# A change to a kernel

A Trainium2 kernel in Tile. Each change is traced through the code before it is run; then its result is given, and at the end why.

## The inputs

From the reference program:

~~~python
D_MODEL = 2048
BATCH = 1
SEQ = 256
DEPTH = 1
A_HEADS = 16
A_KV_HEADS = 4
A_HEAD_DIM = 64
A_GROUP = A_HEADS // A_KV_HEADS
WINDOW = 128
A_BLOCK = 128
A_Q_WIDTH = A_HEADS * A_HEAD_DIM
A_KV_WIDTH = A_KV_HEADS * A_HEAD_DIM
N_BUCKETS = 32
MAX_DISTANCE = 128
B_HEADS = 4
B_KEY_DIM = 128
B_VAL_DIM = 256
B_QK_WIDTH = B_HEADS * B_KEY_DIM
B_V_WIDTH = B_HEADS * B_VAL_DIM
B_GATE_RANK = 16
B_GATE_TAU = 16.0
B_CHUNK = 64
D_FF = -(-(8 * D_MODEL) // (3 * 256)) * 256
EPS = 1e-6
NEG_INF = -1e30
IN_SPLITS = (A_Q_WIDTH, A_KV_WIDTH, A_KV_WIDTH,
             B_QK_WIDTH, B_QK_WIDTH, B_V_WIDTH, B_GATE_RANK, B_V_WIDTH,
             D_MODEL, D_MODEL)
IN_WIDTH = sum(IN_SPLITS)
CHUNK = 64
Q_BLOCK = 128
ROPE_THETA = 500000.0
N_MEM = 256
MLA_HEADS = 8
MLA_NOPE = 128
MLA_ROPE = 64
MLA_V = 128
MLA_Q_LORA = 512
MLA_KV_LORA = 256
DSA_HEADS = 8
DSA_HEAD_DIM = 128
DSA_ROT = DSA_HEAD_DIM // 4
IDX_HEADS = 16
IDX_DIM = 64
IDX_ROT = IDX_DIM // 4
TOPK_MAX = 256
X_HEADS = 4
def setup_inputs(seed=0):
    out = dict(first_inputs(seed))
    for name, value in second_inputs(seed + 1).items():
        if name != "x":
            out[name + "_2"] = value
    return out
def setup_inputs(seed=0):
    import zlib
    import numpy as np
    out = dict(_drawn_inputs(seed))
    spreads = {}
    factors = {'sinks': 4.952,
     'gla_norm_g': 3.458,
     'g_cq_2': 8.0,
     'g_ckv_2': 8.0,
     'g_cross_2': 8.0,
     'g_mem_2': 8.0,
     'g_mlp_2': 9.563,
     'g_final_2': 7.934}
    for name, (base, spread) in spreads.items():
        noise = np.random.default_rng([zlib.crc32(name.encode()), seed]).standard_normal(out[name].shape)
        drawn = base * np.exp(spread * noise) if base else spread * noise
        out[name] = __import__('jax').numpy.asarray(drawn.astype(out[name].dtype))
    for name, factor in factors.items():
        out[name] = (out[name] * factor).astype(out[name].dtype)
    return out
~~~

## The kernel

This version passes the check below. Parts that the changes do not touch are left out, as marked.

~~~python
from contextlib import ExitStack
import concourse.bass as bass
import concourse.tile as tile
from concourse import mybir
from concourse._compat import with_exitstack
F32 = mybir.dt.float32
F32R = mybir.dt.float32r
I32 = mybir.dt.int32
AF = mybir.ActivationFunctionType
ALU = mybir.AluOpType
AX = mybir.AxisListType
P = 128
S = 256
D = 2048
# ... lines 15 to 25 stand in the diff
PI_LIM = 3.1415925
EVEN_FIRST = (0, 2, 1, 3)
class Act:
    def __init__(self, h, l):
        self.pages = [t for _, _, t in h + l]
        self.h, self.l = h, l
    @staticmethod
    def part(parts, k, n):
        for k0, m, t in parts:
            if k0 <= k and k + n <= k0 + m:
                return t[:, k - k0 : k - k0 + n]
        raise IndexError(k)
    def hi(self, k, n=1):
# ... lines 39 to 47 stand in the diff
    tc: tile.TileContext,
    x, norm_mix_g, w_in, sinks, rel_bias, w_gate_up, b_gate, gla_norm_g, w_proj_a, w_proj_b,
    w_out, norm_ffn_g, w_ffn_gate, w_ffn_up, w_ffn_down, norm_final_g, mem_2, positions_2,
    g_mix_2, w_in_2, g_cq_2, g_ckv_2, w_qb_2, w_kvb_2, w_out_2, g_cross_2, g_mem_2, w_q_cross_2,
    w_k_cross_2, w_v_cross_2, w_o_cross_2, g_mlp_2, w_up_2, w_down_2, g_final_2,
    consts, consts_b, out,
):
    nc = tc.nc
    PS = bass.MemoryType.PSUM
    cst = ctx.enter_context(tc.tile_pool(name="cst", bufs=1))
    pages = ctx.enter_context(tc.tile_pool(name="pages", bufs=1))
    bits = ctx.enter_context(tc.tile_pool(name="bits", bufs=1))
    halves = ctx.enter_context(tc.tile_pool(name="halves", bufs=1))
# ... lines 61 to 68 stand in the diff
    free_h = [f"Q{i}" for i in range(NHALF)]
    free_b = [f"B{i}" for i in range(NBIT)]
    low = [NPAGE, NHALF, NBIT]
# ... lines 72 to 78 stand in the diff
        low[:] = [min(a, len(b)) for a, b in zip(low, (free_p, free_h, free_b))]
# ... lines 80 to 96 stand in the diff
            while k < kt:
                n = min(8, kt - k)
                if n <= 4 or not free_p:
                    n = min(n, 4)
                    got.append((k, n, half(f"{nm}{k}", [P, n, S], F32R)))
                else:
                    got.append((k, n, page(f"{nm}{k}", [P, n, S], F32R)))
                k += n
            return got
# ... lines 106 to 113 stand in the diff
    def later(lag, fn):
        pending.append([lag, fn])
    pending = []
    def dense(W, c0, cn, kts, act, jobs, k_off=0, ka=0, src=None, pool=None, first=True, last=True, hold=None, groups=None, evac=None):
        hold = {} if hold is None else hold
        k0 = 0
        for kn in groups or [KG] * (kts // KG):
            if src is None:
                r0 = (k_off + k0) * P
# ... lines 123 to 131 stand in the diff
                for i in range(kn):
                    k = k0 + i
                    end = last and k == kts - 1
                    def three(dst, bk, tok, cols, tr):
                        xh, xl = a.hi(ka + k)[:, 0], a.lo(ka + k)[:, 0]
                        if tok is not None:
                            xh, xl = xh[:, tok], xl[:, tok]
                        wh, wl = hi[:, i, cols], lo[:, i, cols]
                        for j, (u, v) in enumerate(((xh, wh), (xh, wl), (xl, wh)) if not tr else ((xh, wh), (xl, wh), (xh, wl))):
                            st = bk not in seen
                            seen.add(bk)
                            nc.tensor.matmul(
                                dst, lhsT=v if tr else u, rhs=u if tr else v,
                                start=st, stop=end and j == 2, skip_group_check=True,
                            )
                    for kind, off, n, b in jobs:
                        if kind == "N":
                            for t in range(2):
                                if b is None:
# ... lines 151 to 153 left out
                                three(dst, bk, slice(t * P, (t + 1) * P), slice(off, off + n), False)
                        else:
                            for f in range(n // P):
                                g = f if b is None else 2 * b + f
                                dst = acc[:, g // 2, (g % 2) * S : (g % 2 + 1) * S]
                                three(dst, g // 2, None, slice(off + f * P, off + (f + 1) * P), True)
            prog.append(("U", Unit(s, kn, cn, mm, pool is not None and (k0 // KG) % 2 == pool)))
            k0 += kn
# ... lines 162 to 167 stand in the diff
    def sched(u, *steps):
        for gap, fn in steps:
            u += gap
            after.setdefault(int(u), []).append(fn)
        return u
# ... lines 173 to 188 stand in the diff
                else:
                    h = wspl.tile([P, KG, 512], F32R, tag="whi", name="whi")
                    l = wspl.tile([P, KG, 512], F32R, tag="wlo", name="wlo")
                hv = h[:, : u.kn, : u.cn]
# ... lines 193 to 211 stand in the diff
            i += 1
            for p in list(pending):
                p[0] -= 1
                if p[0] <= 0:
                    pending.remove(p)
                    p[1]()
        assert not after and not pending
    def hilo(src, hi, lo, scale=None):
        if scale is None:
            nc.scalar.activation(out=hi, in_=src, func=AF.Copy)
            nc.vector.tensor_sub(out=lo, in0=src, in1=hi.bitcast(F32))
        else:
            nc.scalar.activation(out=hi, in_=src, func=AF.Copy, scale=scale)
            nc.vector.scalar_tensor_tensor(out=lo, in0=src, scalar=scale, in1=hi.bitcast(F32), op0=ALU.mult, op1=ALU.subtract)
    def to_act(src, dst, k, gain=None):
        if gain is None:
            pt = bank("pt", [P, 2, S])
            for a in range(2):
                for t in range(2):
                    nc.tensor.transpose(pt[:, a, t * P : (t + 1) * P], src(t, k + a), ident)
            hilo(pt, dst.hi(k, 2), dst.lo(k, 2))
            return
        for a in range(2):
            pt = bank("pt", [P, S])
# ... lines 236 to 241 stand in the diff
            for t in range(2):
                nc.tensor.transpose(pt[:, a, t * P : (t + 1) * P], src(t, a), ident)
        nc.scalar.activation(out=dst, in_=pt, func=AF.Copy)
    def square_sum(src, acc, n=512):
        j = junk.tile([P, 512], F32, tag="junk", name="junk")
        nc.scalar.activation(out=j[:, :n], in_=src, func=AF.Square, accum_out=acc)
    def rstd(ss, n, dst):
        shape = list(ss.shape)
        v = small("var", shape)
        nc.vector.tensor_scalar(out=v, in0=ss, scalar1=1.0 / n, scalar2=EPS, op0=ALU.mult, op1=ALU.add)
        nc.gpsimd.tensor_tensor(out=dst, in0=v, in1=mhalf[:, : shape[1]], op=ALU.pow)
    def bcast_a(r, scale=1.0):
        dg = bit("dg", [P, 2, P])
        for t in range(2):
            nc.vector.tensor_scalar(out=dg[:, t], in0=ident, scalar1=r[:, t : t + 1], scalar2=scale, op0=ALU.mult, op1=ALU.mult)
        diags.append(dg)
    def bcast_b(dst):
        dg = diags.pop(0)
        pb = bank("pb", [P, S])
        nc.tensor.matmul(pb, lhsT=ones, rhs=dg.rearrange("p t f -> p (t f)"), start=True, stop=True)
        nc.vector.tensor_copy(dst, pb)
        free(dg)
    diags = []
    def scaled(acc, r, dst, n=512):
        nc.scalar.activation(out=dst[:, 0], in_=acc[:, 0, :n], func=AF.Copy, scale=r[:, 0:1])
# ... lines 267 to 273 stand in the diff
    lmat, umat = con[:, 2 * P : 3 * P], con[:, 3 * P : 4 * P]
    ind = con[:, 4 * P : 4 * P + 2]
    invf = con[:, 4 * P + 2 : 4 * P + 58]
    gr = cst.tile([16, P], F32, name="gr")
    gains = cst.tile([P, 102], F32, name="gains")
# ... lines 279 to 282 left out
    st = cst.tile([P, 64], F32, name="st")
    G_MIX, G_FFN, G_MIX2, G_CROSS, G_MEM, G_MLP, G_CQ, G_CKV = 0, 16, 32, 48, 64, 80, 96, 100
    glist = [(norm_mix_g, 16), (norm_ffn_g, 16), (g_mix_2, 16), (g_cross_2, 16), (g_mem_2, 16), (g_mlp_2, 16), (g_cq_2, 4), (g_ckv_2, 2)]
    env = {}
    w1, w2 = w_in[0], w_in_2[0]
    def start(load, split):
        xs = [half(f"x{c}", [P, 2, 512]) for c in range(4)]
# ... lines 290 to 336 left out
        def fn():
            if c == 0:
                env["ssx"] = small("ssx", [P, 2, 4])
            for t in range(2):
                square_sum(env["xs"][c][:, t], env["ssx"][:, t, c : c + 1])
            free(env["xs"][c])
# ... lines 343 to 349 left out
    def attn(nh, nk, score, pv_lhs, out_hi, out_lo, add=None, sink=None, mask=False, parity=False, per=None, order=(0, 1, 2, 3)):
        h = {}
        per = per or 512 // nk
        def a1():
            s = half("p", [P, nh, nk])
            nm = small("nm", [P, nh])
            den = small("den", [P, nh])
            bks = []
            for j0 in range(0, nh, per):
                ps = bank("sc", [P, per, nk])
# ... lines 360 to 363 left out
                if add is not None:
                    nc.vector.tensor_tensor(out=s[:, j0 : j0 + per], in0=ps, in1=add(j0, per), op=ALU.add)
                    src = s[:, j0 : j0 + per]
                else:
                    src = ps
# ... lines 369 to 383 left out
        def a2():
            s = h["p"]
            pT = half("pT", [P, nk // P, nh, P])
            for c in range(nk // P):
                pt = bank("ptr", [P, nh, P])
# ... lines 389 to 428 left out
        def fn(acc):
            if j == 0:
                env["qaT"] = page("qaT", [P, 8, S])
            for b in range(2):
                nc.vector.scalar_tensor_tensor(
                    out=env["qaT"][:, j * 4 + 2 * b : j * 4 + 2 * b + 2], in0=acc[:, b].rearrange("p (f s) -> p f s", f=2),
                    scalar=0.125, in1=env["Rb"][:, None, :].to_broadcast([P, 2, S]), op0=ALU.mult, op1=ALU.mult)
            if j == 1:
                free(env["Rb"])
# ... lines 438 to 461 left out
    def win_attn(g, b):
# ... lines 463 to 469 left out
        def add(j0, n):
            h = (4 * g + j0 // 2) % 8
            return env["bt"][g // 2][:, h : h + 3 : 2, :nk]
        def pv_lhs(c, j):
            return env["varev"][:, 1 - c if b else 0, g * 64 : (g + 1) * 64]
        tok = slice(b * P, (b + 1) * P)
        return attn(
            4, nk, score, pv_lhs, lambda: env["yaT"].hi(2 * g, 2)[:, :, tok], lambda: env["yaT"].lo(2 * g, 2)[:, :, tok],
            add=add, sink=(sinkb[:, 0, 4 * g : 4 * g + 4], sinkb[:, 1, 4 * g : 4 * g + 4]), parity=True, per=2)
# ... lines 479 to 481 left out
        def fn(acc):
            if name not in env:
                env[name] = get()
            scaled(acc, env["r"], env[name][:, :, off : off + n], n)
        return fn
    def evac_vb(j):
        def fn(acc):
            if j == 0:
                env["vb"] = page("vb", [P, 2, 1024])
            o, n = [(0, 348), (348, 346), (694, 330)][j]
            scaled(acc, env["r"], env["vb"][:, :, o : o + n], n)
            if j == 2:
                gl = small("gl", [P, 2, 16])
                for t in range(2):
                    nc.vector.tensor_scalar_mul(out=gl[:, t], in0=acc[:, t, 330:346], scalar1=env["r"][:, t : t + 1])
                env["gl"] = gl
# ... lines 498 to 554 left out
        def fn():
            if h0 == 0:
                env["qdT"] = half("qdT", [P, 4, S])
                env["kdT"] = half("kdT", [P, 4, S])
            to_T(lambda t, a: env["qb"][:, t, (h0 + a) * P : (h0 + a + 1) * P], env["qdT"][:, h0 : h0 + 2])
            to_T(lambda t, a: env["kdec"][:, t, (h0 + a) * P : (h0 + a + 1) * P], env["kdT"][:, h0 : h0 + 2])
            if h0 == 2:
                free(env["qb"], env["kdec"])
        return fn
    def gla_att():
        at = half("attT", [P, 2, 4, P])
        nc.vector.memset(at, 0.0)
        for t in range(2):
            pa = bank("pa", [P, 4, P])
            tok = slice(t * P, (t + 1) * P)
# ... lines 570 to 574 left out
    def gla_state(h):
        def fn():
# ... lines 577 to 582 left out
            for n in range(3):
                r0 = (n % 2) * 64
# ... lines 585 to 592 left out
    def gla_out(h):
        def fn():
# ... lines 595 to 599 left out
            for t in range(2):
                nc.tensor.matmul(po[:, t], lhsT=env["attT"][:, t, h], rhs=vb[:, t, hv], start=True, stop=False, skip_group_check=True)
                for n in (2 * t, 2 * t + 1):
                    if n:
                        r0 = (n % 2) * 64
# ... lines 605 to 614 left out
    def gla_silu(t):
        def fn():
# ... lines 617 to 619 left out
            for c in range(2):
                cs = slice(c * 512, (c + 1) * 512)
                sg = half("sgo", [P, 512])
# ... lines 623 to 636 left out
        def fn():
            if k == 0:
                env["ybT"] = new_act("ybT", 8)
            to_act(lambda t, kk: env["vb"][:, t, kk * P : (kk + 1) * P], env["ybT"], k)
            if k == 6:
                free(env["vb"])
        return fn
    def evac_ga(j):
        def fn(acc):
            if j == 0:
                env["mg"] = [page("mg0", [P, D]), page("mg1", [P, D])]
            for t in range(2):
                nc.scalar.activation(out=env["mg"][t][:, j * 512 : (j + 1) * 512], in_=acc[:, t], func=AF.Sigmoid, scale=env["r"][:, t : t + 1])
        return fn
    def evac_pa(j):
        def fn(acc):
            for t in range(2):
                m = env["mg"][t][:, j * 512 : (j + 1) * 512]
                nc.vector.tensor_tensor(out=m, in0=m, in1=acc[:, t], op=ALU.mult)
        return fn
    def evac_gb(j):
        def fn(acc):
            env["sgb"] = half("sgb", [P, 2, 512])
            for t in range(2):
                nc.scalar.activation(out=env["sgb"][:, t], in_=acc[:, t], func=AF.Sigmoid, scale=env["r"][:, t : t + 1])
        return fn
    def evac_pb(j):
        def fn(acc):
# ... lines 665 to 667 left out
            for t in range(2):
                m = mg[t][:, j * 512 : (j + 1) * 512]
                nc.vector.tensor_tensor(out=sgb[:, t], in0=sgb[:, t], in1=acc[:, t], op=ALU.mult)
                nc.vector.tensor_tensor(out=m, in0=m, in1=sgb[:, t], op=ALU.add)
# ... lines 672 to 674 left out
            def tr(k, lastk):
                def g():
                    to_act(lambda t, kk: mg[t][:, kk * P : (kk + 1) * P], env["mT"], k)
                    if lastk:
                        free(*mg)
                return g
# ... lines 681 to 692 stand in the diff
                for t in range(2):
                    make(j, t, acc, h[t][:, j * 512 : (j + 1) * 512])
                for t in range(2):
# ... lines 696 to 702 stand in the diff
        s2 = small("s2", [P, 2])
        nc.vector.reduce_sum(out=s2, in_=env[ssname], axis=AX.X)
        rstd(s2, D, st[:, col : col + 2])
        return st[:, col : col + 2]
    def load_x(j):
        def fn():
            xr = half("xr", [P, 2, 512])
            nc.gpsimd.dma_start(xr, x[0, :, j * 512 : (j + 1) * 512].rearrange("(t p) f -> p t f", p=P))
            env[f"xr{j}"] = xr
        return fn
    def make_h1(j, t, acc, dst):
        xr = env[f"xr{j}"]
# ... lines 715 to 746 stand in the diff
            for t in range(2):
                d = env["h"][t][:, j * 512 : (j + 1) * 512]
                nc.vector.tensor_tensor(out=d, in0=d, in1=acc[:, t], op=ALU.add)
            if j == 3:
                free(env["ffT"])
        return fn
    def make_h2(j, t, acc, dst):
        nc.vector.tensor_tensor(out=dst, in0=dst, in1=acc[:, t], op=ALU.add)
# ... lines 755 to 757 left out
        nc.vector.tensor_tensor(out=dst, in0=dst, in1=env["gf"][:, j * 512 : (j + 1) * 512], op=ALU.mult)
        if j == 3 and t == 1:
            free(env["gf"], env["ffT"])
    res_h2 = residual("u2T", G_MIX2, "ssx2", make_h2)
    def load_gf():
        env["gf"] = page("gf", [P, D])
# ... lines 764 to 782 left out
    def rope_table(i):
        def fn():
            ang = env["ang"]
            kk = small("kk", [P, 2, 56])
# ... lines 787 to 812 left out
        def fn(acc):
            if j == 0:
                r_two()
                env["ck"] = page("ck", [P, 2, 832])
            scaled(acc, env["r"], env["ck"][:, :, j * 416 : (j + 1) * 416], 416)
# ... lines 818 to 835 left out
        def fn():
            ck = env["ck"]
            if i == 0:
                env["cqT"] = new_act("cqT", 4)
                env["ckvT"] = new_act("ckvT", 2)
            if i < 2:
                to_act(lambda t, kk: ck[:, t, kk * P : (kk + 1) * P], env["cqT"], 2 * i, G_CQ)
            else:
                to_act(lambda t, kk: ck[:, t, 512 + kk * P : 512 + (kk + 1) * P], env["ckvT"], 0, G_CKV)
# ... lines 845 to 852 left out
    def krope_b():
        kr2 = env["kr2"]
        env["krT"] = bit("krT", [P, S])
        pt = bank("ptk", [P, S])
# ... lines 857 to 861 left out
        def fn(acc):
            if j == 0:
                env[name] = page(name, [P, 8, S])
            for b in range(2):
                nc.vector.tensor_tensor(
                    out=env[name][:, j * 4 + 2 * b : j * 4 + 2 * b + 2], in0=acc[:, b].rearrange("p (f s) -> p f s", f=2),
                    in1=env[Rn][:, None, :].to_broadcast([P, 2, S]), op=ALU.mult)
# ... lines 869 to 876 left out
        def fn():
            to_T(lambda t, a: env["qr"][:, t, (2 * i + a) * P : (2 * i + a + 1) * P], env["qrT"][:, 2 * i : 2 * i + 2])
            if i == 1:
                free(env["qr"])
        return fn
    def evac_mv(j):
        def fn(acc):
            if j == 0:
                env["mv"] = page("mv", [P, 2, 1024])
            scaled(acc, st[:, 30:32], env["mv"][:, :, j * 512 : (j + 1) * 512])
            if j == 1:
                free(env["cqT"], env["ckvT"], env["Rq"], env["Rkv"])
        return fn
    def mla_attn(g, qt):
        nk = P * (qt + 1)
        tok = slice(qt * P, (qt + 1) * P)
# ... lines 893 to 909 left out
        def fn(acc):
            if j == 0:
                env["qi"] = page("qi", [P, 2, 1024])
                env["kiw"] = half("kiw", [P, 2, 144])
            if j < 2:
                scaled(acc, env["r"], env["qi"][:, :, j * 368 : (j + 1) * 368], 368)
            else:
                scaled(acc, env["r"], env["qi"][:, :, 736:1024], 288)
                for t in range(2):
                    nc.vector.tensor_scalar_mul(out=env["kiw"][:, t, 64:144], in0=acc[:, t, 288:368], scalar1=env["r"][:, t : t + 1])
# ... lines 920 to 928 left out
    def idx_k():
        kiw = env["kiw"]
        env["kiT"] = bit("kiT", [P, S])
        pt = bank("pti", [P, S])
# ... lines 933 to 937 left out
        def fn():
            if i == 0:
                env["qiT"] = page("qiT", [P, 8, S])
            to_T(lambda t, a: env["qi"][:, t, (2 * i + a) * P : (2 * i + a + 1) * P], env["qiT"][:, 2 * i : 2 * i + 2])
            if i == 3:
                free(env["qi"])
        return fn
    def idx_score(qt, h0):
        nk = P * (qt + 1)
        per = 512 // nk
        def fn():
            if h0 == 0:
                env["isc"] = bit("isc", [P, S])
            tok = slice(qt * P, (qt + 1) * P)
            for par in range(2):
                ps = bank("psi", [P, per, nk])
# ... lines 954 to 989 left out
        def fn(acc):
            env[f"vd{j}"] = half("vd", [P, 2, 512])
            scaled(acc, env["r"], env[f"vd{j}"])
        return fn
    def evac_qk(name, j, sc):
        def fn(acc):
# ... lines 996 to 1003 left out
            def tr(i):
                def g():
                    to_T(lambda t, a: t_[:, t, (2 * i + a) * P : (2 * i + a + 1) * P], env[f"{name}{j}"][:, 2 * i : 2 * i + 2])
                    if i == 1:
                        free(t_)
                return g
# ... lines 1010 to 1013 left out
    def dsa_attn(g, qt):
        nk = P * (qt + 1)
        tok = slice(qt * P, (qt + 1) * P)
        def score(j, dst):
            nc.tensor.matmul(dst, lhsT=env[f"qd{g}"][:, j, tok], rhs=env[f"kd{g}"][:, j, :nk], start=True, stop=True)
        def add(j0, n):
            return env["sel"][:, qt, :nk][:, None, :].to_broadcast([P, n, nk])
# ... lines 1021 to 1032 left out
        def fn():
            if c == 0:
                env["ssm"] = cst.tile([P, 2, 4], F32, name="ssm")
                env["memT"] = new_act("memT", 16)
            m = half("mem", [P, 2, 512])
            nc.gpsimd.dma_start(m, mem_2[0, :, c * 512 : (c + 1) * 512].rearrange("(t p) f -> p t f", p=P))
            env[f"mem{c}"] = m
# ... lines 1040 to 1053 left out
        def fn(acc):
            env[name] = half(name, [P, 4, S])
            for b in range(2):
                nc.vector.tensor_tensor(
                    out=env[name][:, 2 * b : 2 * b + 2], in0=acc[:, b].rearrange("p (f s) -> p f s", f=2),
                    in1=env[Rn][:, None, :].to_broadcast([P, 2, S]), op=ALU.mult)
# ... lines 1060 to 1064 left out
        def fn():
            env[name] = bit(name, [P, S])
            bcast_b(env[name])
        return fn
    def evac_vx(i):
        def fn(acc):
            if i == 0:
                env["vx"] = half("vx", [P, 2, 512])
                env["xoT"] = new_act("xoT", 4)
            scaled(acc, st[:, 40:42], env["vx"][:, :, i * 256 : (i + 1) * 256], 256)
            if i == 1:
                free(env["memT"])
        return fn
    def cross_attn(qt):
        tok = slice(qt * P, (qt + 1) * P)
# ... lines 1080 to 1083 left out
    def cross_pv(h0, get):
        def fn():
# ... lines 1086 to 1092 left out
            hilo(po, env["xoT"].hi(h0, 2), env["xoT"].lo(h0, 2))
# ... lines 1094 to 1096 left out
    def make_x4(j, t, acc, dst):
        nc.vector.tensor_tensor(out=dst, in0=dst, in1=acc[:, t], op=ALU.add)
    res_x4 = residual("x4T", G_MLP, "ssx4", make_x4)
    def evac_wide(j, first):
        def fn(acc):
            if first:
                env["r"] = rnorm("ssx4", 48)
            if j == 0:
                env["ffT"] = new_act("ffT", 16)
            u = half("u", [P, 2, 512])
# ... lines 1107 to 1113 stand in the diff
        env["gfin"] = page("gfin", [P, D])
        row_bc(env["gfin"], g_final_2.rearrange("(o d) -> o d", o=1))
    def last_sums(j, t, acc):
        if "ssx5" not in env:
            env["ssx5"] = small("ssx5", [P, 2, 4])
        cs = slice(j * 512, (j + 1) * 512)
        d = env["h"][t][:, cs]
        nc.vector.tensor_tensor(out=d, in0=d, in1=acc[:, t], op=ALU.add)
        square_sum(d, env["ssx5"][:, t, j : j + 1])
    def evac_last(j):
        def fn(acc):
            for t in range(2):
                last_sums(j, t, acc)
            if j < 2:
                last_gain(j)
        return fn
    def last_gain(j):
        cs = slice(j * 512, (j + 1) * 512)
        for t in range(2):
            d = env["h"][t][:, cs]
            nc.gpsimd.tensor_tensor(out=d, in0=d, in1=env["gfin"][:, cs], op=ALU.mult)
    def last_chunk():
        W, c0, hold, kept = w_down_2[0], 1536, {}, []
        def mm_half(t, k0, hi, lo):
            acc, a, tok = hold[t], env["ffT"], slice(t * P, (t + 1) * P)
            for i in range(KG):
                xh, xl = a.hi(k0 + i)[:, 0, tok], a.lo(k0 + i)[:, 0, tok]
                for j, (u, v) in enumerate(((xh, hi[:, i]), (xh, lo[:, i]), (xl, hi[:, i]))):
                    nc.tensor.matmul(acc[:, t], lhsT=u, rhs=v, start=k0 + i == 0 and j == 0, stop=k0 + i == 15 and j == 2)
        for k0 in range(0, 16, KG):
# ... lines 1144 to 1154 stand in the diff
            for t in range(2):
                last_sums(3, t, hold[t])
                if t == 0:
                    for k0, hi, lo in kept:
                        mm_half(1, k0, hi, lo)
# ... lines 1160 to 1162 left out
                r = st[:, 52 + t : 53 + t]
                rstd(s2, D, r)
                nc.vector.tensor_tensor(out=h[:, c0:], in0=h[:, c0:], in1=env["gfin"][:, c0:], op=ALU.mult)
                for c in range(4):
                    d = h[:, c * 512 : (c + 1) * 512]
                    if c % 2:
                        nc.scalar.activation(out=d, in_=d, func=AF.Copy, scale=r)
# ... lines 1170 to 1172 left out
        F(finish)
    full = [("N", 0, 512, None)]
    fullT = [("T", 0, 512, None)]
    A = lambda n: (lambda: env[n])
    def attention(u, gap, items, d2=4, d3=2):
# ... lines 1178 to 1196 left out
    for j, (o, n) in enumerate([(2560, 348), (2908, 346), (3254, 346)]):
        dense(w1, o, n, 16, A("uT"), [("N", 0, n, None)], evac=evac_vb(j))
    u = sched(
        U(), (1, gla_gate), (2, gla_log), (4, gla_decay), (1, gla_exp(0)), (2, gla_exp(1)), (3, gla_tr(0)), (1, gla_tr(2)), (3, gla_att))
    for j in range(2):
        dense(w1, 3600 + 512 * j, 512, 16, A("uT"), full, evac=evac_to("og", lambda: page("og", [P, 2, 1024]), 512, 512 * j))
    for h in range(4):
        u = sched(u, (2, gla_state(h)), (3, gla_out(h)))
    u = sched(max(u, U()), (2, gla_silu(0)), (2, gla_silu(1)), (3, gla_yT(0)), (1, gla_yT(2)), (1, gla_yT(4)), (1, gla_yT(6)))
    for j in range(4):
        dense(w1, 4624 + 512 * j, 512, 16, A("uT"), full, evac=evac_ga(j))
        dense(w_proj_a[0], 512 * j, 512, 8, A("yaT"), full, evac=evac_pa(j))
    assert u < U()
    F(lambda: free(env["yaT"]))
    for j in range(4):
        dense(w1, 6672 + 512 * j, 512, 16, A("uT"), full, evac=evac_gb(j))
        dense(w_proj_b[0], 512 * j, 512, 8, A("ybT"), full, evac=evac_pb(j))
    for j in range(4):
        sched(U() - 3, (0, load_x(j)))
# ... lines 1216 to 1229 stand in the diff
    for j in range(2):
        dense(w2, 416 * j, 416, 16, A("u2T"), [("N", 0, 416, None)], evac=evac_ck(j))
    sched(U(), (1, ck_stats), (3, ck_R), (1, ck_tr(0)), (1, ck_tr(1)), (1, ck_tr(2)), (1, krope_a), (4, krope_b))
    for j in range(3):
        dense(w2, 3904 + 368 * j, 368, 16, A("u2T"), [("N", 0, 368, None)], evac=evac_qi(j))
    qbv = w_qb_2[0].rearrange("(k p) (h c) -> k p h c", p=P, c=192)
    kvv = w_kvb_2[0].rearrange("(k p) (h c) -> k p h c", p=P, c=256)
    sched(U(), (2, q_rope), (4, q_rope_tr(0)), (1, q_rope_tr(1)))
    sched(U(), (0, idx_rope), (4, idx_k), (1, idx_tr(0)), (1, idx_tr(1)), (1, idx_tr(2)), (1, idx_tr(3)))
    dense(None, 0, 512, 4, A("cqT"), full, src=heads(qbv, 0, 8, 128, 192), evac=evac_qr)
    for j in range(2):
        dense(None, 0, 512, 4, A("cqT"), fullT, src=heads(qbv, 4 * j, 4, 0, 128), evac=evac_T("qnT", j, "Rq"))
    for j in range(2):
        dense(None, 0, 512, 2, A("ckvT"), fullT, src=heads(kvv, 4 * j, 4, 0, 128), evac=evac_T("knT", j, "Rkv"))
    for j in range(2):
        dense(None, 0, 512, 2, A("ckvT"), full, src=heads(kvv, 4 * j, 4, 128, 256), evac=evac_mv(j))
    u = attention(U() + 1, 2.5, [mla_attn(g, qt) for g in range(2) for qt in range(2)])
# ... lines 1247 to 1279 left out
    c0, c1 = cross_attn(0), cross_attn(1)
# ... lines 1281 to 1307 left out
_OUTS = [((1, 256, 2048), "float32")]
# ... lines 1309 to 1331 left out
def kernel(**inputs):
# ... lines 1333 to 1341 left out
    for name, a in given.items():
        arrays[f"in_{name}_dram"] = a
        args.append(nc.dram_tensor(f"in_{name}_dram", a.shape, _mybir.dt.from_np(a.dtype), kind="ExternalInput").ap())
    for i, (shape, dtype) in enumerate(_OUTS):
        dt = _mybir.dt.from_np(_np.dtype(dtype))
        args.append(nc.dram_tensor(f"out_{i}_dram", shape, dt, kind="ExternalOutput").ap())
# ... lines 1348 to 1350 left out
    got = tuple(r.results[0][f"out_{i}_dram"] for i in range(len(_OUTS)))
    return got[0]
~~~

## The check

Each version is built for the chip and then run in the instruction-level simulator with its race detector on. The run must end, and the outputs must be finite and agree with the reference within bounds. A version can fail by a data race, a semaphore race, a deadlock, NaN or inf, wrong values, a read of memory that it has not written, or a refusal by the build. The simulator fills memory that was never written with NaN and refuses most reads of bytes that still belong to an earlier tile. Tile gives a tile its slot at its first write; tiles of one tag take their slots in the order in which the code first writes them, while other ready work may be reordered; a deadlock over slots is found when the kernel is built.

## Change 1, to the kernel above

~~~diff
--- before.py
+++ after.py
@@ -15,11 +15,11 @@
 EPS = 1e-6
 NEG = -1e30
 KG = 2
-LEAD = 3
+LEAD = 4
 RAWB = 6
 NPAGE = 12
-NHALF = 8
-NBIT = 8
+NHALF = 6
+NBIT = 5
 TWO_PI = 6.283185307179586
 TWO_PI_PARTS = (6.0, 0.28125, 253 / 2**17, TWO_PI - 6.28125 - 253 / 2**17)
 MAGIC = 12582912.0
@@ -39,9 +39,34 @@
         return self.part(self.h, k, n)
     def lo(self, k, n=1):
         return self.part(self.l, k, n)
+class Sums:
+    def __init__(self, kinds, new):
+        self.kinds, self.pages, self.at, last = kinds, [], [], None
+        for i, kind in enumerate(kinds):
+            if kind == "S":
+                t = new(f"sum{i}")
+                self.pages.append(t)
+                self.at.append((t, 0, 4))
+            elif last is None:
+                last = new(f"sum{i}")
+                self.pages.append(last)
+                self.at.append((last, 0, 2))
+            else:
+                self.at.append((last, 4, 2))
+                last = None
+    def parts(self, p):
+        t, o, n = self.at[p]
+        return t[:, o : o + n], t[:, o + n : o + 2 * n]
+class Acc:
+    def __init__(self, tiles):
+        self.tiles = tiles
+    def __getitem__(self, key):
+        return self.tiles[key[1]][(key[0], *(key[2:] or (slice(None),)))]
+class Quad:
+    pass
 class Unit:
-    def __init__(self, src, kn, cn, mm, pool=False, keep=False):
-        self.src, self.kn, self.cn, self.mm, self.pool, self.keep = src, kn, cn, mm, pool, keep
+    def __init__(self, src, kn, cn, mm, pool=False, keep=False, quad=None, part=None):
+        self.src, self.kn, self.cn, self.mm, self.pool, self.keep, self.quad, self.part = src, kn, cn, mm, pool, keep, quad, part
 @with_exitstack
 def kernel_body(
     ctx: ExitStack,
@@ -61,8 +86,8 @@
     wraw = ctx.enter_context(tc.tile_pool(name="wraw", bufs=RAWB))
     wspl = ctx.enter_context(tc.tile_pool(name="wspl", bufs=LEAD + 1))
     sm = ctx.enter_context(tc.tile_pool(name="sm", bufs=4))
-    psa = ctx.enter_context(tc.tile_pool(name="psa", bufs=2, space=PS))
-    pss = ctx.enter_context(tc.tile_pool(name="pss", bufs=4, space=PS))
+    wsum = ctx.enter_context(tc.tile_pool(name="wsum", bufs=2))
+    psum = ctx.enter_context(tc.tile_pool(name="psum", bufs=1, space=PS))
     dram = ctx.enter_context(tc.tile_pool(name="dram", bufs=1, space=bass.MemoryType.DRAM))
     ctx.enter_context(tc.manual_schedule())
     free_p = [f"P{i}" for i in range(NPAGE)]
@@ -72,7 +97,7 @@
     owner = {}
     def take(lst, pool, name, shape, dt):
         if not lst:
-            raise RuntimeError(f"no room for {name}: {sorted((v[1], v[3]) for v in owner.values())}")
+            raise RuntimeError(f"no room for {name}: {sorted((str(v[1]), v[3]) for v in owner.values())}")
         tag = lst.pop(0)
         t = pool.tile(shape, dt, tag=tag, name=name)
         owner[id(t)] = (lst, tag, t, name)
@@ -80,17 +105,43 @@
         return t
     def page(name, shape, dt=F32):
         return take(free_p, pages, name, shape, dt)
+    split_pages = []
     def half(name, shape, dt=F32):
-        return take(free_h, halves, name, shape, dt) if free_h else page(name, shape, dt)
+        if free_h:
+            return take(free_h, halves, name, shape, dt)
+        for sp in split_pages:
+            if sp["free"]:
+                break
+        else:
+            sp = {"page": page(name, [P, 2, 1024]), "free": [0, 1]}
+            split_pages.append(sp)
+        i, n = sp["free"].pop(0), 1
+        for m in shape[1:]:
+            n *= m
+        v = sp["page"][:, i, :n]
+        if dt is not F32:
+            v = v.bitcast(dt)
+        if len(shape) > 2:
+            names = "abcde"[: len(shape) - 1]
+            v = v.rearrange(f"p ({' '.join(names)}) -> p {' '.join(names)}", **dict(zip(names, shape[1:])))
+        v = v[: shape[0]]
+        owner[id(v)] = (sp, i, v, name)
+        return v
     def bit(name, shape, dt=F32):
         return take(free_b, bits, name, shape, dt)
     def free(*ts):
         for t in ts:
-            if isinstance(t, Act):
+            if isinstance(t, (Act, Sums)):
                 free(*t.pages)
             else:
                 lst, tag = owner.pop(id(t))[:2]
-                lst.append(tag)
+                if isinstance(lst, dict):
+                    lst["free"].append(tag)
+                    if len(lst["free"]) == 2:
+                        split_pages.remove(lst)
+                        free(lst["page"])
+                else:
+                    lst.append(tag)
     def new_act(name, kt):
         def parts(nm):
             got, k = [], 0
@@ -106,8 +157,20 @@
         return Act(parts(name + "h"), parts(name + "l"))
     def small(name, shape, dt=F32):
         return sm.tile(shape, dt, tag="s" + str(shape[1:]), name=name)
+    rot, pair = [4, 5, 6, 7], [0]
     def bank(name, shape):
-        return pss.tile(shape, F32, tag="ps", name=name)
+        rot.append(rot.pop(0))
+        return psum.tile(shape, F32, tag=f"b{rot[-1]}", name=name)
+    def new_acc():
+        if len(rot) == 1:
+            rot[:], pair[0] = [4, 5, 6, 7], 0
+        b = 2 * pair[0]
+        pair[0] = 1 - pair[0]
+        return Acc([psum.tile([P, 512], F32, tag=f"b{b + i}", name="acc") for i in range(2)])
+    def new_seven():
+        rot[:] = [7]
+        at = {1: 0, 3: 1, 5: 4, 7: 5, 6: 6, 4: 2, 2: 3}
+        return {i: psum.tile([P, 512], F32, tag=f"b{b}", name="acc") for i, b in at.items()}
     prog = []
     def F(fn):
         prog.append(("F", fn))
@@ -123,9 +186,10 @@
                 s = [(lambda r, kn=kn: r[:, :kn, :cn], W[r0 : r0 + kn * P, c0 : c0 + cn].rearrange("(k p) f -> p k f", p=P))]
             else:
                 s = src(k0, kn)
+            s = [s]
             def mm(hi, lo, k0=k0, kn=kn):
                 if k0 == 0 and first:
-                    hold["acc"] = psa.tile([P, 2, 512], F32, tag="acc", name="acc")
+                    hold["acc"] = new_acc()
                     hold["seen"] = set()
                 acc, seen = hold["acc"], hold["seen"]
                 a = act()
@@ -162,6 +226,79 @@
         if last and evac is not None:
             F(lambda: evac(hold["acc"]))
         return hold
+    def dense2(Wa, ca, Wb, cb, kts, act, sums, kinds, evac):
+        n, hold, last_s = kts // 2, {}, max(i for i, k in enumerate(kinds) if k == "S")
+        assert kinds[0] == "S" and kinds[n - 1] == "C"
+        def blk(W, c, k, m=1):
+            return W[k * P : (k + m) * P, c : c + 512].rearrange("(k p) f -> p k f", p=P)
+        def three(i, a, w, stop=False):
+            g = hold["g"][i]
+            st = i not in hold["seen"]
+            hold["seen"].add(i)
+            for j, (u, v) in enumerate(((a[0], w[0]), (a[0], w[1]), (a[1], w[0]))):
+                nc.tensor.matmul(g, lhsT=u, rhs=v, start=st and j == 0, stop=stop and j == 2, skip_group_check=True)
+        def begin():
+            hold["g"], hold["seen"] = new_seven(), set()
+        for p in range(n):
+            k = 2 * p
+            def q(t, i, k=k):
+                tok, a = slice(t * P, (t + 1) * P), act()
+                return a.hi(k + i)[:, 0, tok], a.lo(k + i)[:, 0, tok]
+            def sm_(i, p=p):
+                h, l = sums().parts(p)
+                return h[:, i], l[:, i]
+            if kinds[p] == "S":
+                qd = Quad()
+                fin = p == last_s
+                def mx(hi, lo, p=p, q=q, sm_=sm_, fin=fin):
+                    if p == 0:
+                        begin()
+                    three(1, q(0, 0), (hi[:, 0], lo[:, 0]), fin)
+                    three(3, sm_(3), (hi[:, 1], lo[:, 1]))
+                def mu(hi, lo, sm_=sm_, fin=fin):
+                    three(5, sm_(0), (hi[:, 0], lo[:, 0]))
+                    three(7, sm_(2), (hi[:, 1], lo[:, 1]), fin)
+                def mv(hi, lo, q=q, sm_=sm_, fin=fin):
+                    three(6, sm_(1), (hi[:, 0], lo[:, 0]), fin)
+                    three(4, q(1, 1), (hi[:, 1], lo[:, 1]))
+                    if fin:
+                        hold["c"] = early(hold["g"])
+                def my(hi, lo, q=q):
+                    three(2, q(0, 1), (hi[:, 0], lo[:, 0]))
+                x = [(lambda r: r[:, 0:1], blk(Wb, cb, k)), (lambda r: r[:, 1:2], blk(Wa, ca, k + 1))]
+                y = [(lambda r: r[:, 0:1], blk(Wa, ca, k)), (lambda r: r[:, 1:2], blk(Wb, cb, k + 1))]
+                for src, kn, mm, part in (([x, y], 2, mx, "x"), ([], 2, mu, "u"), ([], 2, mv, "v"), ([], 1, my, "y")):
+                    prog.append(("U", Unit(src, kn, 512, mm, quad=qd, part=part)))
+            else:
+                end = p == n - 1
+                def ma(hi, lo, q=q, sm_=sm_, end=end):
+                    for i in range(2):
+                        three(5, q(1, i), (hi[:, i], lo[:, i]), end and i == 1)
+                    for i in range(2):
+                        three(3, sm_(i), (hi[:, i], lo[:, i]), end and i == 1)
+                def mb(hi, lo, q=q, end=end):
+                    for i in range(2):
+                        three(2, q(0, i), (hi[:, i], lo[:, i]), end and i == 1)
+                    for i in range(2):
+                        three(4, q(1, i), (hi[:, i], lo[:, i]), end and i == 1)
+                for W, c, mm in ((Wa, ca, ma), (Wb, cb, mb)):
+                    prog.append(("U", Unit([[(lambda r: r, blk(W, c, k, 2))]], 2, 512, mm)))
+        def early(g):
+            c = [half("c0", [P, 2, 512]), half("c1", [P, 2, 512])]
+            nc.scalar.activation(out=c[0][:, 1], in_=g[1], func=AF.Copy)
+            nc.vector.tensor_tensor(out=c[0][:, 0], in0=c[0][:, 1], in1=g[6], op=ALU.add)
+            nc.vector.tensor_tensor(out=c[1][:, 1], in0=c[0][:, 0], in1=g[7], op=ALU.add)
+            return c
+        def finish():
+            g, c = hold["g"], hold["c"]
+            add = lambda out, a, i: nc.vector.tensor_tensor(out=out, in0=a, in1=g[i], op=ALU.add)
+            add(c[0][:, 0], c[0][:, 0], 5)
+            add(c[0][:, 0], c[0][:, 0], 3)
+            add(c[1][:, 0], c[1][:, 1], 5)
+            add(c[0][:, 1], c[0][:, 1], 2)
+            add(c[1][:, 1], c[1][:, 1], 4)
+            evac(c)
+        F(finish)
     after = {}
     def U():
         return sum(kind == "U" for kind, _ in prog)
@@ -173,16 +310,39 @@
     def emit(start):
         us = [e for kind, e in prog if kind == "U"]
         raws, spl = {}, {}
+        ahead = {"next": 0, "raw": 0}
         def load(i):
-            if i < len(us):
+            if i != ahead["next"]:
+                return
+            ahead["next"] += 1
+            raws[i] = []
+            for pieces in us[i].src:
                 r = wraw.tile([P, KG, 512], F32, tag="raw", name="raw")
-                for dst, ap in us[i].src:
+                for dst, ap in pieces:
                     nc.sync.dma_start(dst(r), ap)
-                raws[i] = r
+                raws[i].append(r)
+                ahead["raw"] += 1
+        def load_more():
+            while ahead["next"] < len(us) and ahead["raw"] + len(us[ahead["next"]].src) <= RAWB:
+                load(ahead["next"])
         def split(i):
             if i < len(us):
-                u = us[i]
-                r = raws.pop(i)[:, : u.kn, : u.cn]
+                u, q = us[i], us[i].quad
+                got = raws.pop(i)
+                gone = 1
+                if q is None:
+                    r = got[0]
+                elif u.part == "x":
+                    q.x, q.y = got
+                    q.u = wsum.tile([P, 2, 512], F32, tag="sum", name="wu")
+                    q.v = wsum.tile([P, 2, 512], F32, tag="sum", name="wv")
+                    nc.vector.tensor_tensor(out=q.u, in0=q.x, in1=q.y[:, 0:1].to_broadcast([P, 2, 512]), op=ALU.subtract)
+                    r = q.x
+                elif u.part == "y":
+                    r = q.y[:, 1:2]
+                else:
+                    r, gone = (q.u if u.part == "u" else q.v), 0
+                r = r[:, : u.kn, : u.cn]
                 if u.keep:
                     hl = page("kept", [P, 2, KG, 512], F32R)
                     h, l = hl[:, 0], hl[:, 1]
@@ -193,19 +353,23 @@
                 nc.scalar.activation(out=hv, in_=r, func=AF.Copy)
                 eng = nc.gpsimd if u.pool else nc.vector
                 eng.tensor_tensor(out=l[:, : u.kn, : u.cn], in0=r, in1=hv.bitcast(F32), op=ALU.subtract)
+                if u.part == "x":
+                    nc.vector.tensor_tensor(out=q.v[:, 0], in0=q.x[:, 1], in1=q.u[:, 0], op=ALU.add)
+                    nc.vector.tensor_tensor(out=q.v[:, 1], in0=q.y[:, 1], in1=q.v[:, 0], op=ALU.subtract)
                 spl[i] = (h, l)
+                ahead["raw"] -= gone
         start(load, split)
         for j in range(LEAD):
             if j > 1:
                 split(j)
-            load(j + RAWB)
+            load_more()
         i = 0
         for kind, e in prog:
             if kind == "F":
                 e()
                 continue
             split(i + LEAD)
-            load(i + LEAD + RAWB)
+            load_more()
             e.mm(*spl.pop(i))
             for fn in after.pop(i, ()):
                 fn()
@@ -236,6 +400,29 @@
             for t in range(2):
                 nc.tensor.transpose(pt[:, t * P : (t + 1) * P], src(t, k + a), ident)
             hilo(pt, dst.hi(k + a)[:, 0], dst.lo(k + a)[:, 0], gains[:, gain + k + a : gain + k + a + 1])
+    def to_act_sums(src, dst, sums, k, gain):
+        f = half("f", [P, 4, S])
+        pt = bank("pt", [P, 2, S])
+        for a in range(2):
+            for t in range(2):
+                nc.tensor.transpose(pt[:, a, t * P : (t + 1) * P], src(t, k + a), ident)
+        for a in range(2):
+            nc.scalar.activation(out=f[:, a], in_=pt[:, a], func=AF.Copy, scale=gains[:, gain + k + a : gain + k + a + 1])
+        hilo(f[:, 0:2], dst.hi(k, 2), dst.lo(k, 2))
+        a1, a2 = f[:, 0:2, :P], f[:, 0:2, P:]
+        h, l = sums.parts(k // 2)
+        if sums.kinds[k // 2] == "S":
+            v = f[:, 2:4].rearrange("p a (b s) -> p (a b) s", b=2)
+            stt = nc.vector.scalar_tensor_tensor
+            stt(out=v[:, 0], in0=a2[:, 0], scalar=-1.0, in1=a2[:, 1], op0=ALU.mult, op1=ALU.subtract)
+            nc.vector.tensor_sub(out=v[:, 2], in0=a1[:, 0], in1=a2[:, 0])
+            stt(out=v[:, 1], in0=v[:, 0], scalar=-1.0, in1=a1[:, 0], op0=ALU.mult, op1=ALU.subtract)
+            nc.vector.tensor_sub(out=v[:, 3], in0=a1[:, 1], in1=v[:, 1])
+        else:
+            v = f[:, 2].rearrange("p (b s) -> p b s", b=2)
+            nc.vector.tensor_sub(out=v, in0=a1, in1=a2)
+        hilo(v, h, l)
+        free(f)
     def to_T(src, dst):
         pt = bank("ptT", [P, 2, S])
         for a in range(2):
@@ -267,7 +454,7 @@
         nc.vector.tensor_scalar_mul(out=dst[:, 1], in0=acc[:, 1, :n], scalar1=r[:, 1:2])
     def row_bc(dst, src):
         nc.gpsimd.dma_start(dst, src.to_broadcast(list(dst.shape)))
-    junk = ctx.enter_context(tc.tile_pool(name="junk", bufs=2))
+    junk = ctx.enter_context(tc.tile_pool(name="junk", bufs=1))
     NCON = consts.shape[1]
     con = cst.tile([P, NCON], F32, name="con")
     ident, jrev = con[:, 0:P], con[:, P : 2 * P]
@@ -681,12 +868,14 @@
             for a in range(2):
                 later(2 + a, tr(4 * j + 2 * a, j == 3 and a == 1))
         return fn
-    def residual(name_T, gain, ssname, make):
+    def residual(name_T, gain, ssname, make, kinds=None):
         def evac(j):
             def fn(acc):
                 if j == 0:
                     env[ssname] = small(ssname, [P, 2, 4])
                     env[name_T] = new_act(name_T, 16)
+                    if kinds is not None:
+                        env[name_T + "s"] = Sums(kinds, lambda nm: half(nm, [P, 8, P], F32R))
                 if "h" not in env:
                     env["h"] = [page("h0", [P, D]), page("h1", [P, D])]
                 h = env["h"]
@@ -696,7 +885,11 @@
                     square_sum(h[t][:, j * 512 : (j + 1) * 512], env[ssname][:, t, j : j + 1])
                 for a in range(2):
                     k = 4 * j + 2 * a
-                    later(2 + a, lambda k=k: to_act(lambda t, kk: h[t][:, kk * P : (kk + 1) * P], env[name_T], k, gain))
+                    src = lambda t, kk: h[t][:, kk * P : (kk + 1) * P]
+                    if kinds is None:
+                        later(2 + a, lambda k=k: to_act(src, env[name_T], k, gain))
+                    else:
+                        later(2 + a, lambda k=k: to_act_sums(src, env[name_T], env[name_T + "s"], k, gain))
             return fn
         return evac
     def rnorm(ssname, col):
@@ -715,32 +908,28 @@
         nc.vector.tensor_tensor(out=dst, in0=xr[:, t], in1=acc[:, t], op=ALU.add)
         if t == 1:
             free(xr)
-    res_h1 = residual("zT", G_FFN, "ssh1", make_h1)
-    def evac_gate(j):
-        def fn(acc):
-            if j == 0:
-                env["r"] = rnorm("ssh1", 16)
-            env["sg"] = half("sg", [P, 2, 512])
-            for t in range(2):
-                nc.scalar.activation(out=env["sg"][:, t], in_=acc[:, t], func=AF.Silu, scale=env["r"][:, t : t + 1])
-        return fn
-    def ff_tr(gu, j, lag):
+    kinds_z = "SCCSCSCC"
+    res_h1 = residual("zT", G_FFN, "ssh1", make_h1, kinds_z)
+    def ff_tr(gu, j, lag, gone):
         def tr(a):
             def g():
-                to_act(lambda t, kk: gu[:, t, (kk - 4 * j) * P : (kk - 4 * j + 1) * P], env["ffT"], 4 * j + 2 * a)
+                to_act(lambda t, kk: gu(t)[:, (kk - 4 * j) * P : (kk - 4 * j + 1) * P], env["ffT"], 4 * j + 2 * a)
                 if a == 1:
-                    free(gu)
+                    free(*gone)
             return g
         for a in range(2):
-            later(lag + a, tr(a))
-    def evac_up(j, n):
-        def fn(acc):
+            later(lag + 2 * a, tr(a))
+    def evac_gu(j, n, first):
+        def fn(c):
+            if first:
+                env["r"] = rnorm("ssh1", 16)
             if j == 0:
                 env["ffT"] = new_act("ffT", 4 * n)
-            sg = env["sg"]
-            for t in range(2):
-                nc.vector.scalar_tensor_tensor(out=sg[:, t], in0=acc[:, t], scalar=env["r"][:, t : t + 1], in1=sg[:, t], op0=ALU.mult, op1=ALU.mult)
-            ff_tr(sg, j, 1)
+            for t in range(2):
+                nc.scalar.activation(out=c[t][:, 0], in_=c[t][:, 0], func=AF.Silu, scale=env["r"][:, t : t + 1])
+            for t in range(2):
+                nc.vector.scalar_tensor_tensor(out=c[t][:, 0], in0=c[t][:, 1], scalar=env["r"][:, t : t + 1], in1=c[t][:, 0], op0=ALU.mult, op1=ALU.mult)
+            ff_tr(lambda t: c[t][:, 0], j, 4, c)
         return fn
     def evac_down(j):
         def fn(acc):
@@ -1107,7 +1296,7 @@
             for t in range(2):
                 nc.scalar.activation(out=u[:, t], in_=acc[:, t], func=AF.Relu, scale=env["r"][:, t : t + 1])
             nc.vector.tensor_tensor(out=u, in0=u, in1=u, op=ALU.mult)
-            ff_tr(u, j, 2)
+            ff_tr(lambda t: u[:, t], j, 2, [u])
         return fn
     def load_gfin():
         free(env["x4T"])
@@ -1144,11 +1333,11 @@
             def mm(hi, lo, k0=k0):
                 if k0 == 0:
                     for t in range(2):
-                        hold[t] = psa.tile([P, 2, 512], F32, tag="acc", name="acc")
+                        hold[t] = new_acc()
                 kept.append((k0, hi, lo))
                 mm_half(0, k0, hi, lo)
             r0 = (48 + k0) * P
-            src = [(lambda r: r, W[r0 : r0 + KG * P, c0 : c0 + 512].rearrange("(k p) f -> p k f", p=P))]
+            src = [[(lambda r: r, W[r0 : r0 + KG * P, c0 : c0 + 512].rearrange("(k p) f -> p k f", p=P))]]
             prog.append(("U", Unit(src, KG, 512, mm, pool=(k0 // KG) % 2 == 1, keep=k0 < 16 - (LEAD + 1) * KG)))
         def finish():
             last_gain(2)
@@ -1216,14 +1405,14 @@
         dense(w_out[0], 512 * j, 512, 16, A("mT"), full, evac=res_h1(j))
     F(lambda: free(env["mT"]))
     parts = [(0, 4), (4, 4), (8, 3)]
+    zsums = A("zTs")
     for i, (c0, n) in enumerate(parts):
         for j in range(n):
             o = (c0 + j) * 512
-            dense(w_ffn_gate[0], o, 512, 16, A("zT"), full, evac=evac_gate(j if i == 0 else 9))
-            dense(w_ffn_up[0], o, 512, 16, A("zT"), full, evac=evac_up(j, n))
+            dense2(w_ffn_gate[0], o, w_ffn_up[0], o, 16, A("zT"), zsums, kinds_z, evac_gu(j, n, i == 0 and j == 0))
         if i == 2:
             sched(U() - 10, (0, load_gf))
-            F(lambda: free(env["zT"]))
+            F(lambda: free(env["zT"], env["zTs"]))
         for j in range(4):
             dense(w_ffn_down[0], 512 * j, 512, 4 * n, A("ffT"), full, k_off=4 * c0, evac=res_h2(j) if i == 2 else evac_down(j))
     sched(U() - 80, (0, rope_angles), (10, rope_table(0)), (10, rope_table(1)))
~~~

### Trace

**Step 1. Hunks in order.**
- Constants: `LEAD` 3→4, `NHALF` 8→6, `NBIT` 8→5.
- New classes `Sums`, `Acc`, `Quad`; `Unit` gains `quad` and `part`.
- Pools: `psa` and `pss` become `psum` with tags b0..b7, one slot each; `wsum` (2 slots) is new; `junk` goes 2→1.
- `half` falls back to half of a split page; `free` learns that form.
- `bank`, `new_acc` and `new_seven` assign PSUM banks by hand.
- `dense2` runs seven products for gate and up together.
- `emit` counts raw tiles and forms u and v.
- `to_act_sums` writes zT plus the sums.
- `residual` takes `kinds`; `evac_gu` replaces `evac_gate` and `evac_up`; `ff_tr` gets new lags.
- `last_chunk` and the FFN loop use the new calls.

**Step 2. Space.** Halves give back 8 KiB, bits probably 3, junk 2. `wspl` adds 8 and `wsum` adds 8. The net growth is about 3 KiB per partition. The sizes of `cst` and `sm` are partly left out, so no total can be formed.

**Step 3. PSUM banks.** Is a bank used twice at once? `new_seven` maps `{1: 0, 3: 1, 5: 4, 7: 5, 6: 6, 4: 2, 2: 3}`, so products hold b0..b6 and `rot[:] = [7]` leaves b7 for transposes. `finish` reads g2..g5 in an F before the next unit that starts a group. `new_acc` resets `rot` to 4..7 only at the first down unit, after that F. Each product has its own bank, so one group's start, which per the Trainium skill's PSUM page clears bits over the whole bank, cannot disturb another. Each vector add has one PSUM input, also within that page's rule.

**Step 4. The algebra.** Write A11..A22 for token block and k, with Wa = gate and Wb = up. x = [Wb k, Wa k+1] and y = [Wa k, Wb k+1]. u = [Wb k − Wa k, Wa k+1 − Wa k]. v0 = Wa k+1 + u0; v1 = Wb k+1 − v0. Sums are s0 = −(A21+A22), s1 = A21+A22−A11, s2 = A11−A21, s3 = A12−s1. This is Winograd's form with the columns swapped: gate0 = g1+g6+g5+g3, gate1 = g1+g6+g7+g5, up0 = g1+g2, up1 = g1+g6+g7+g4. `early` and `finish` build exactly these. In a C pair, g5 takes A2·Wa and g3 takes (A1−A2)·Wa, which gives gate0 = A1·Wa. With "SCCSCSCC", `last_s` is 5; g1, g6 and g7 get no product after `early`. The values are right.

**Step 5. Raw and split tiles.** `wspl` has 5 slots, and `split(i + LEAD)` before `mm(i)` keeps units i..i+4, five tiles. For a quad, x is last read in the "x" split, which counts it gone; y is counted at "y". `ahead["raw"] + len(...) <= RAWB` bounds six slots. The wu and wv tiles of one quad are read by its u and v splits before the next quad's x split writes. This closes.

**Step 6. Sums written in time.** The last `res_h1` evacuation queues k=12 and k=14 at lags 2 and 3, so they land after units 2 and 3 of the first `dense2`. Its pair p=6 begins at unit 4+2+2+4+2+4 = 18, so they are ready. The sums occupy three S tiles and three tiles shared by the C pairs, six in all.

**Step 7. Room for c0/c1.** c is taken at unit 16 of a 22-unit `dense2` and freed 6 units after `finish`, before the next take. No overlap appears.

**Step 8. The new lags in `ff_tr`.** The lines are `later(lag + 2 * a, tr(a))` and `ff_tr(lambda t: c[t][:, 0], j, 4, c)`, so the two transposes carry lags 4 and 6. The removed call was `ff_tr(sg, j, 1)`, with lags 1 and 2. Does the down projection read `ffT` before the later transposes write it?

`emit` runs an F at once, without decrementing. After each unit's `e.mm`, every pending entry loses 1 and fires at 0. So lag 4 fires after the fourth following unit (units 0..3), and lag 6 after the sixth (units 0..5).

Parts 0 and 1, n=4, down has `kts` = 16, eight units; unit m reads k = 2m and 2m+1. For j=3, `tr(0)` writes k=12,13 after unit 3; unit 6 reads them. `tr(1)` writes k=14,15 after unit 5; unit 7 reads them. Both are in time.

Part 2, `(8, 3)`, n=3, down has `kts` = 12, six units. For j=2, `tr(0)` writes k=8,9 after unit 3; unit 4 reads them, just in time. `tr(1)` writes k=10,11 after unit 5. Unit 5 itself reads k=10,11 through `a.hi(ka + k)` in its `e.mm`. The read stands in the code before the write.

Could units lie between that `finish` and the down projection? Only `sched(U() - 10, (0, load_gf))` and an F that frees zT and zTs stand there; neither adds a unit. The lag does not shrink elsewhere in the printed lines.

**Step 9. What those bytes hold.** `evac_down(3)` of part 1 frees `ffT`; part 2's `evac_gu` with j=0 calls `new_act("ffT", 4 * n)`, kt=12. That gives a page for k=0..7 and, since n=4, a `half` [P,4,S] for k=8..11, in hi and lo. If c0 and c1 leave no half tag free, this falls to a split page; the sums' split page, if any, keeps both sides busy until zTs is freed, so a new page tile is opened. With a free tag it is a new half tile. In either case the tile is new, its first write is k=8,9, and the k=10,11 columns have no writer before unit 5's matmuls. They are unwritten or carry an earlier tile's bytes.

A dependency tracker orders a read after writes already traced; here the write comes later, so it becomes a write after a read. The read does not wait for that write, so no deadlock arises from it. The read then happens on every schedule.

**Step 10. Remaining places.** The wide MLP uses lag 2, giving 2 and 4; its next consumer is left out in part, so nothing is concluded. `last_chunk` keeps k0 = 0, 2, 4 in pages and five units in `wspl`, matching LEAD+1. `Acc.__getitem__` handles `acc[:, t]` and `acc[:, g // 2, a:b]`.

**Step 11. Weighing.** The certain fault is the third part's down projection, unit 5 of j=0, which reads ffT k=10,11 one firing too early. A build refusal for lack of room cannot be excluded, as totals are hidden, but nothing printed shows it. A stale split-page view would give wrong values instead, but the printed allocation leads to a fresh tile. The forecast is that the simulator refuses this read.

Verdict before the run: it reads memory that it has not written, or goes out of bounds (chance of passing: 4 in 100).

### Result

The version read memory that it had not written, or went out of bounds.

~~~text
RuntimeError: Attempt to read data for sbuf tensor ffTh8_9614 (id: 1641) accessed memory that's potentially conflicting with
  - ffTh0_7561 (line 102, id: 1262)
~~~

## Trying a fix

Step 8 found this fault. `ffTh8_9614` is part 2's k=8..11 tile, whose k=10,11 columns unit 5 reads before lag 6 fires. `ffTh0_7561`, an earlier `ffT` page, still owns those bytes. The repair must fire `tr(1)` by lag 5; `later(lag + 2 * a, tr(a))` set the excess.

~~~diff
--- before.py
+++ after.py
@@ -919,5 +919,5 @@
             return g
         for a in range(2):
-            later(lag + 2 * a, tr(a))
+            later(lag + a, tr(a))
     def evac_gu(j, n, first):
         def fn(c):
~~~

The lags become 4 and 5. In part 2, k=8,9 are written after unit 3 and read by unit 4; k=10,11 are written after unit 4 and read by unit 5. Parts 0 and 1 keep more slack, and the wide MLP returns to its former 2 and 3. Tiles are freed one unit earlier, so room does not tighten, though tags may rotate differently. A later fault hidden by the stopped run remains the main risk; the seven-product algebra recomputes correctly. Chance of passing: 87 in 100.

The patched version passed the check.

The run confirms that lags 4 and 5 put both writes ahead of their reads; the patched version was not run on a chip. The patch cures the fault. It gives up the two-unit gap between transposes in every `ff_tr` call, though of the three FFN parts only part 2 needed that. The wide MLP, back at lags 2 and 3, shows no fault in the printed lines, and no run tested its lags alone.

## Why change 1 failed

The deciding rule comes from the code: a lag L set in an `F` entry fires after the L-th following unit's `e.mm`, so a write has to have a lag no larger than the number of the unit that reads it, counted from 0. Before the change, `ff_tr(sg, j, 1)` gave lags 1 and 2, well ahead of units 4 and 5 in the shortest down projection.

A chip would be harmed by the code's order: unit 5 multiplies stale bytes into the result.

The trace in hindsight. Step 8 decided it, and its counts for the 16-wide parts also hold. Step 6 counts one unit too many: numbered from 0 as in step 8, its lags 2 and 3 fire after units 1 and 2, not 2 and 3; its conclusion stands.

Step 9 left open whether k=8..11 sat in a half tile or a split page, and whether the bytes were unwritten or an earlier tile's; its claim that the sums' split page stays busy rested on allocations not shown. The message settles the bytes as an earlier tile's, likely in page space. Step 2 formed no total because lines are left out; the build reaching the simulator settles that doubt. Step 10 left the wide MLP open on unseen lines; the patched version also moves its lags from 2 and 4 to 2 and 3, so the pass does not show whether 2 and 4 were safe there.

To carry over. When a change lengthens a deferred write's lag counted in work units, recount it against the consumer's shortest case (here the 12-wide part, not the 16-wide ones), and check that the write fires before the unit that reads those columns.
